# A change to a kernel

A Trainium2 kernel in Tile for eight cores. Each change is traced through the code before it is run; then its result is given, and at the end why.

## The inputs

From the reference program:

~~~python
D_MODEL = 2048
BATCH = 1
SEQ = 256
DEPTH = 1
MEM_LEN = 256
CONV_WIDTH = 1024
CONV_K = 31
SSM_WIDTH = 1024
SSM_GROUP = 16
SSM_GROUPS = SSM_WIDTH // SSM_GROUP
SSM_STATE = 64
XA_HEADS = 4
XA_HEAD_DIM = D_MODEL // XA_HEADS
D_FF = 5632
FFN_K = 3
EPS = 1e-6
DT_MIN = 1e-3
DT_MAX = 1e-1
IN_COLS = 2 * CONV_WIDTH + SSM_WIDTH + 2 * D_MODEL
kernel_name = "griffin_gated_conformer_s5_hybrid"
~~~

The reference program's inputs, by name, type and shape, before any split over the cores:

~~~text
x: bfloat16 [1, 256, 2048]
mem: bfloat16 [1, 256, 2048]
mix_norm_g: bfloat16 [1, 2048]
w_in: bfloat16 [1, 2048, 7168]
conv_dw_w: bfloat16 [1, 31, 1024]
conv_dw_b: bfloat16 [1, 1024]
conv_ln_g: bfloat16 [1, 1024]
conv_ln_b: bfloat16 [1, 1024]
conv_w_pw: bfloat16 [1, 1024, 2048]
ssm_a_re: bfloat16 [1, 64, 64]
ssm_a_im: bfloat16 [1, 64, 64]
ssm_log_dt: bfloat16 [1, 64]
ssm_b_re: bfloat16 [1, 64, 64, 16]
ssm_b_im: bfloat16 [1, 64, 64, 16]
ssm_c_re: bfloat16 [1, 64, 16, 64]
ssm_c_im: bfloat16 [1, 64, 16, 64]
ssm_d: bfloat16 [1, 1024]
ssm_w_glu: bfloat16 [1, 1024, 4096]
w_out: bfloat16 [1, 2048, 2048]
xa_norm_g: bfloat16 [1, 2048]
mem_norm_g: bfloat16 [1, 2048]
xa_w_q: bfloat16 [1, 2048, 2048]
xa_w_kv: bfloat16 [1, 2048, 4096]
xa_w_o: bfloat16 [1, 2048, 2048]
ffn_norm_g: bfloat16 [1, 2048]
ffn_w_up: bfloat16 [1, 2048, 11264]
ffn_dw_w: bfloat16 [1, 3, 11264]
ffn_w_down: bfloat16 [1, 5632, 2048]
final_norm_g: bfloat16 [2048]
~~~

## The kernel

This version passes the check below. Parts that the changes do not touch are left out, as marked.

~~~python
import math
from concourse import mybir
import concourse.bass as bass
from concourse.masks import make_identity
BF = mybir.dt.bfloat16
F = mybir.dt.float32
H = mybir.dt.float16
A = mybir.AluOpType
ACT = mybir.ActivationFunctionType
X = mybir.AxisListType.X
AX = ("core_a", "core_b", "hbm")
G = [list(range(8))]
EPS = 1e-6
MAGIC = 12582912.0
TWO_PI = 6.2831845
S5 = 86016
GW = 123648
HC = 135936
def input_shard_spec():
    return {
        "mem": (None, None, AX),
        "xa_norm_g": (None, AX),
# ... lines 23 to 42 left out
def kernel(tc, ins, outs):
    nc = tc.nc
    V, S, T, P, SY = nc.vector, nc.scalar, nc.tensor, nc.gpsimd, nc.sync
    sync_dep = mybir.DependencyInfo(mybir.DependencyClass.Sync, mybir.DependencyReason.DATA)
    pid = SY.partition_id()
# ... lines 48 to 53 left out
    ):
        def sb(shape, dt, name):
            return pool.tile(shape, dt, name=name)
        def ob(shape, dt, name, off):
            return ov.tile(shape, dt, name=name, offset=off)
        def bank(name, dt=F):
            n = 512 if dt == F else 1024
            return pp.tile([128, n], dt, name=name, tag="bank")
        chain = []
        def wload(out, in_, depth=2):
            d = SY.dma_start(out=out, in_=in_)
            if len(chain) >= depth:
                tc.add_manual_dep(d.ins, chain[-depth].ins.name, sync_dep, reason="pace weights")
            chain.append(d)
            return d
        def wloads(tile, src, parts=2):
            n = tile.shape[1] // parts
            for i in range(parts):
                wload(tile[:, i * n : (i + 1) * n], src[:, i * n : (i + 1) * n])
        def exchange(moves):
            with tc.collective(replica_groups=G, shared_outs=[m[0] for m in moves], sems=1) as cc:
                (r,) = cc.sems
                tot = 0
                for dst, src, kw in moves:
                    tot += cc.remote_dma_broadcast_einops(dst, src, remote_sem=r, **kw)
                cc.wait_inc(r, tot, acquire=[m[0] for m in moves])
# ... lines 80 to 88 left out
        onb = sb([128, 1], BF, "onb")
        V.memset(onb[:], 1.0)
        dmy = sb([128, 1], F, "dmy")
        SY.dma_start(out=xs[:, :, 0:512], in_=xv[:, :, 0:512])
        S.dma_start(out=vecg[:], in_=ins["mix_norm_g"][0].rearrange("(r c) -> r c", c=128))
        SY.dma_start(out=xs[:, :, 512:1024], in_=xv[:, :, 512:1024])
        S.activation(dmy[:], onb[:], ACT.Exp)
        S.dma_start(out=ldt[:], in_=ins["ssm_log_dt"][0].rearrange("(j g) -> j g", g=2))
        SY.dma_start(out=xs[:, :, 1024:1536], in_=xv[:, :, 1024:1536])
        S.dma_start(out=vecs[0:4, :], in_=ins["ssm_a_re"][0].rearrange("(j g) p -> j (g p)", g=2))
        SY.dma_start(out=xs[:, :, 1536:2048], in_=xv[:, :, 1536:2048])
        S.dma_start(out=vecs[4:8, :], in_=ins["ssm_a_im"][0].rearrange("(j g) p -> j (g p)", g=2))
        wv = ins["w_in"][0].rearrange("(k p) c -> p k c", p=128)
        win = ob([128, 16, 896], BF, "win", 0)
        w_ssm, w_ca, w_cb, w_ga, w_gb = (win[:, :, 0:128], win[:, :, 128:256], win[:, :, 256:384], win[:, :, 384:640], win[:, :, 640:896])
        wloads(w_ssm, wv[:, :, bass.ds(2048 + pid * 128, 128)])
        S.dma_start(out=vecs[8:39, :], in_=ins["conv_dw_w"][0])
        for i, nm in enumerate(("ssm_b_re", "ssm_b_im")):
            S.dma_start(out=Bn[:, i], in_=ins[nm][0].rearrange("(j g) p h -> (g p) j h", g=2))
        XAG, MEG, FFG, DWB, SSD, LNG, LNB = 0, 2, 4, 6, 7, 8, 9
        SY.dma_start(out=ms[:], in_=ins["mem"][0].rearrange("(a p) d -> p a d", p=128))
# ... lines 110 to 113 left out
        SY.dma_start(out=xo[:], in_=xv[:, :, bass.ds(pid * 256, 256)])
# ... lines 115 to 127 left out
        idf = sb([128, 128], F, "idf")
# ... lines 129 to 142 left out
        on8 = sb([8, 1], F, "on8")
# ... lines 144 to 153 left out
        idh = sb([128, 128], H, "idh")
# ... lines 155 to 157 left out
        with nc.allow_low_precision("0/1 mask"):
            V.tensor_reduce(mask8[:], idf[:].rearrange("p (g h) -> p g h", h=16), X, A.add)
            V.tensor_reduce(mg2[:], idf[:].rearrange("p (g h) -> p g h", h=64), X, A.add)
        def rsqrt_cols(dst, src, scale):
            V.tensor_scalar(dst, src, scale, EPS, A.mult, A.add)
            P.tensor_tensor(dst, dst, nhalf[0 : dst.shape[0], 0 : dst.shape[1]], A.pow)
        def bcast_cols(col, name, eng=None):
            ps = bank("bc_" + name)
            for a in range(2):
                T.matmul(ps[:, a * 128 : (a + 1) * 128], col[:, a : a + 1].to_broadcast([128, 128]), idf[:], start=True, stop=True)
            t = sb([128, 256], F, "rb_" + name)
            (S.copy if eng is None else eng.tensor_copy)(t[:], ps[:, 0:256])
            return t
        def rstd_bcast(es, name, eng=None):
            ps = bank("ps_" + name)
            for a in range(2):
                T.matmul(ps[:, a : a + 1], es[:, a * 128 : (a + 1) * 128], on8[:], start=True, stop=True)
            col = sb([128, 2], F, "col_" + name)
            rsqrt_cols(col[:], ps[:, 0:2], 1.0 / 2048)
            return bcast_cols(col, name, eng)
        def sumsq_row(sq, name):
            ps = bank("sq_" + name)
            for c in range(2):
                T.matmul(ps[0:1, 0:256], onb[:], sq[:, c, :], start=c == 0, stop=c == 1)
            st = sb([1, 256], F, "st_" + name)
            V.tensor_copy(st[:], ps[0:1, 0:256])
            return st
        def vec_T(src, n, name, copy=True):
            ps = bank("pv_" + name, BF)
            T.transpose(ps[:, 0:n], src[:, :], idb[0:n, 0:n])
            t = sb([128, n], F, "vT_" + name)
            if not copy:
                return t, ps
            V.tensor_copy(t[:], ps[:, 0:n])
            return t
        def proj(w, src, col, ps):
            for k in range(16):
                T.matmul(ps, w[:, k, col : col + 128], src[:, k // 2, k % 2, :], start=k == 0, stop=k == 15)
# ... lines 196 to 199 left out
        dt_, ar, u1, mg, phi, cs, sn, t1, t2, nr, ni, den, zr, zi, k1, fr, k2, t3, t4, mdt = (sc[:, i] for i in range(20))
        def x_chunk(q):
            ptx = bank(f"ptx{q}", BF)
            pv = ptx[:].rearrange("p (k t) -> p k t", k=4)
            for k in range(4):
                for a in range(2):
                    T.transpose(pv[:, k, a * 128 : (a + 1) * 128], xs[:, a, (q * 4 + k) * 128 : (q * 4 + k + 1) * 128], idb[:])
            for k in range(4):
                kc = q * 4 + k
                V.tensor_scalar(xall[:, kc // 2, kc % 2], pv[:, k], vG[:, kc : kc + 1], None, A.mult)
        def x_sq(q2):
            for a in range(2):
                jk = ob([128, 1024], BF, "jk", HC + a * 2048)
                S.activation(jk[:], xs[:, a, q2 * 1024 : (q2 + 1) * 1024], ACT.Square, accum_out=xsq[:, a * 2 + q2 : a * 2 + q2 + 1])
# ... lines 214 to 216 left out
        dgw = ob([128, 31, 128], BF, "dgw", S5 + 29696)
        def dgw_part(k0, k1_):
            P.tensor_tensor(dgw[:, k0:k1_], idb[:].unsqueeze(1).to_broadcast([128, k1_ - k0, 128]), dw2[:, k0:k1_].unsqueeze(2).to_broadcast([128, k1_ - k0, 128]), A.mult)
        def frac(out, u, tmp):
            V.tensor_scalar(tmp, u, MAGIC, MAGIC, A.add, A.subtract)
            V.tensor_tensor(out, u, tmp, A.subtract)
# ... lines 223 to 237 left out
        V.tensor_tensor(mdt, dt_, ar, A.mult)
        V.tensor_scalar(u1, u1, 1.0 / (2 * math.pi), None, A.mult)
        x_chunk(3)
        S.activation(mg, mdt, ACT.Exp)
        x_sq(1)
        frac(phi, u1, k1)
        V.tensor_scalar(t3, phi, 0.25, None, A.add)
        frac(fr, t3, k2)
        V.tensor_tensor(t1, ar, ar, A.mult)
        V.tensor_tensor(t2, ai, ai, A.mult)
        for i in range(2):
            for g in range(2):
                V.tensor_tensor(bd[:, i].rearrange("p (j x) -> p j x", x=160)[:, :, g * 16 : g * 16 + 16], Bn[:, i], mg2[:, g : g + 1].unsqueeze(2).to_broadcast([128, 4, 16]), A.mult)
        V.tensor_tensor(den, t1, t2, A.add)
        V.reciprocal(den, den)
        dgw_part(0, 8)
# ... lines 254 to 258 left out
        S.activation(sn, phi, ACT.Sin, scale=TWO_PI)
        S.activation(cs, fr, ACT.Sin, scale=TWO_PI)
        us = sb([128, 256], H, "us")
        pu = bank("pu")
        proj(w_ssm, xall, 0, pu[:, 0:256])
        ang = ob([128, 4, 256], F, "ang", S5 + 4096)
        kk = ob([128, 4, 256], F, "kk", S5 + 8192)
        tc_ = ob([128, 4, 256], BF, "tc_", S5)
        ts_ = ob([128, 4, 256], BF, "ts_", S5 + 2048)
        hs = ob([128, 4, 256], H, "hs", S5 + 12288 + 2560)
        def table(jp):
            js = slice(2 * jp, 2 * jp + 2)
            for j in (2 * jp, 2 * jp + 1):
                V.tensor_scalar(ang[:, j], tix[:], phi[:, j : j + 1], None, A.mult)
            V.tensor_scalar(kk[:, js], ang[:, js], MAGIC, MAGIC, A.add, A.subtract)
            V.tensor_tensor(kk[:, js], ang[:, js], kk[:, js], A.subtract)
            S.activation(hs[:, js], kk[:, js], ACT.Sin, scale=TWO_PI / 2)
            S.activation(hs[:, js], hs[:, js], ACT.Square, scale=math.sqrt(2.0))
            S.activation(ts_[:, js], kk[:, js], ACT.Sin, scale=TWO_PI)
        table(0)
        rx_ = bcast_cols(xcol, "x", V)
        pwb = bank("pwb", BF)
        for i in range(2):
            for j in range(4):
                T.transpose(pwb[:, (i * 4 + j) * 128 : (i * 4 + j + 1) * 128], bd[:, i, j * 128 : (j + 1) * 128], idb[:])
        WB = ob([128, 8, 128], BF, "WB", S5 + 24576)
        S.activation(WB[:].rearrange("p a b -> p (a b)"), pwb[:], ACT.Copy)
        V.tensor_tensor(us[:], pu[:, 0:256], rx_[:], A.mult)
        table(1)
        vP = vec_T(vecp, 10, "p")
        pt = bank("pt_m", BF)
        ptv = pt[:, 0:512].rearrange("p (c t) -> p c t", c=2)
        for c in range(2):
            for a in range(2):
                T.transpose(ptv[:, c, a * 128 : (a + 1) * 128], ms[:, a, c * 128 : (c + 1) * 128], idb[:])
        zin = ob([128, 2, 4, 256], BF, "zin", S5 + 8192)
        zz = ob([128, 2, 4, 256], BF, "zz", S5 + 12288)
        bu = ob([128, 2, 4, 256], BF, "bu", S5 + 4096)
        tm = ob([128, 4, 4, 256], BF, "tm", S5 + 16384)
        for jp in range(2):
            for i in range(2):
                pb = bank(f"pb{jp}{i}")
                for j in range(2):
                    T.matmul(pb[:, j * 256 : (j + 1) * 256], WB[:, i * 4 + jp * 2 + j, :], us[:], start=True, stop=True)
                S.activation(bu[:, i, 2 * jp : 2 * jp + 2].rearrange("p j t -> p (j t)"), pb[:], ACT.Copy)
        xg = sb([128, 2, 256], H, "xg_m")
        for c in range(2):
            V.tensor_scalar(xg[:, c], ptv[:, c], vP[:, MEG + c : MEG + c + 1], None, A.mult)
        sq = sb([128, 2, 256], BF, "sqt_m")
        S.activation(sq[:], ptv, ACT.Square)
        for jp in range(2):
            js = slice(2 * jp, 2 * jp + 2)
            V.tensor_scalar(tc_[:, js], hs[:, js], -1.0, 1.0, A.mult, A.add)
        dgd = sb([128, 128], BF, "dgd")
        def s5_in(jp):
            js = slice(2 * jp, 2 * jp + 2)
            V.tensor_tensor(tm[:, 0, js], bu[:, 0, js], tc_[:, js], A.mult)
            V.tensor_tensor(tm[:, 3, js], bu[:, 0, js], ts_[:, js], A.mult)
            V.tensor_tensor(tm[:, 1, js], bu[:, 1, js], ts_[:, js], A.mult)
            V.tensor_tensor(tm[:, 2, js], bu[:, 1, js], tc_[:, js], A.mult)
            V.tensor_tensor(zin[:, 0, js], tm[:, 0, js], tm[:, 1, js], A.add)
            V.tensor_tensor(zin[:, 1, js], tm[:, 2, js], tm[:, 3, js], A.subtract)
        def s5_scan(jp):
            for j in (2 * jp, 2 * jp + 1):
                for i in range(2):
                    V.tensor_tensor_scan(zz[:, i, j], mg[:, j : j + 1].to_broadcast([128, 256]), zin[:, i, j], 0.0, A.mult, A.add)
        def s5_out(jp):
            js = slice(2 * jp, 2 * jp + 2)
            V.tensor_tensor(tm[:, 0, js], zz[:, 0, js], tc_[:, js], A.mult)
            V.tensor_tensor(tm[:, 1, js], zz[:, 1, js], ts_[:, js], A.mult)
            V.tensor_tensor(tm[:, 2, js], zz[:, 0, js], ts_[:, js], A.mult)
            V.tensor_tensor(tm[:, 3, js], zz[:, 1, js], tc_[:, js], A.mult)
        s5_in(0)
        pcb = bank("pcb")
        proj(w_cb, xall, 0, pcb[:, 0:256])
        cb = sb([128, 256], F, "cb")
        V.tensor_tensor(cb[:], pcb[:, 0:256], rx_[:], A.mult)
        S.activation(cb[:], cb[:], ACT.Tanh, scale=0.5)
        psm = bank("sq_m")
        for c in range(2):
            T.matmul(psm[0:1, 0:256], onb[:], sq[:, c, :], start=c == 0, stop=c == 1)
        st = sb([1, 256], F, "st_m")
        S.activation(st[:], psm[0:1, 0:256], ACT.Copy)
        mall = ob([128, 8, 2, 256], H, "all_m", 77824)
        es_m = sb([8, 256], F, "es_m")
# ... lines 344 to 351 left out
        V.tensor_tensor(ca[:], pca[:, 0:256], rx_[:], A.mult)
        V.scalar_tensor_tensor(hp[:, 30:286], cb[:], 1.0, ca[:], A.add, A.mult)
        gt = sb([128, 2, 2, 256], F, "gt")
        def gate(i, w, c):
            pg = bank(f"pg{i}{c}")
            proj(w, xall, c * 128, pg[:, 0:256])
            V.tensor_tensor(gt[:, i, c], pg[:, 0:256], rx_[:], A.mult)
            S.activation(gt[:, i, c], gt[:, i, c], ACT.Tanh, scale=0.5)
        pwc = bank("pwc", BF)
        cdv = cd[:].rearrange("p i g s -> p i (g s)")
        for i in range(2):
            for j in range(4):
                T.transpose(pwc[:, (i * 4 + j) * 128 : (i * 4 + j + 1) * 128], cdv[:, i, j * 128 : (j + 1) * 128], idb[:])
        WCr = ob([128, 2, 4, 128], BF, "WCr", HC + 10240)
        S.activation(WCr[:].rearrange("p i j c -> p (i j c)"), pwc[:], ACT.Copy)
        P.tensor_tensor(ni, mg, sn, A.mult)
        P.tensor_tensor(nr, mg, cs, A.mult)
# ... lines 369 to 377 left out
        WC = ob([128, 12, 128], BF, "WC", S5 + 26624)
# ... lines 379 to 388 left out
        P.tensor_tensor(wct[:, 1], WCr[:, 1], zrb, A.mult)
        P.tensor_tensor(WC[:, 4:8], wct[:, 0], wct[:, 1], A.add)
        V.tensor_scalar(dgd[:], idb[:], vP[:, SSD : SSD + 1], None, A.mult)
        s5_out(0)
        gate(0, w_ga, 0)
        pcv = bank("pcv")
        for k in range(31):
            T.matmul(pcv[:, 0:256], dgw[:, k], hp[:, k : k + 256], start=k == 0, stop=k == 30)
        s5_in(1)
        s5_scan(1)
        gate(0, w_ga, 1)
        hc = sb([128, 256], H, "hc")
        V.tensor_scalar(hc[:], pcv[:, 0:256], vP[:, DWB : DWB + 1], None, A.add)
        hsq = sb([128, 256], BF, "hsq")
        S.activation(hsq[:], hc[:], ACT.Square)
        phs = bank("phs")
        T.matmul(phs[0:1, 0:256], onh[:], hc[:], start=True, stop=True)
        T.matmul(phs[0:1, 256:512], onb[:], hsq[:], start=True, stop=True)
        hst = sb([1, 512], F, "hst")
        S.activation(hst[:], phs[0:1, :], ACT.Copy)
        hes = sb([8, 512], F, "hes")
        exchange([(hes[:], hst[:], dict(repeat="R p f -> S (R p) f"))])
        V.tensor_tensor(tm[:, 0, 2:4], zz[:, 0, 2:4], tc_[:, 2:4], A.mult)
        V.tensor_tensor(tm[:, 1, 2:4], zz[:, 1, 2:4], ts_[:, 2:4], A.mult)
        V.tensor_tensor(tm[:, 2, 2:4], zz[:, 0, 2:4], ts_[:, 2:4], A.mult)
        V.tensor_tensor(tm[:, 3, 2:4], zz[:, 1, 2:4], tc_[:, 2:4], A.mult)
        py = bank("py")
        T.matmul(py[:, 0:256], dgd[:], us[:], start=True, stop=False)
        for j in range(4):
            for q, w in enumerate((0, 8, 4, 4)):
                T.matmul(py[:, 0:256], WC[:, w + j, :], tm[:, q, j], start=False, stop=(j == 3 and q == 3))
        y = sb([128, 256], H, "y")
        S.activation(y[:], py[:, 0:256], ACT.Gelu_apprx_tanh)
        S.activation(dmy[:], onb[:], ACT.Silu)
        yall = ob([128, 8, 256], H, "yall", HC + 4096)
        exchange([(yall[:], y[:], dict(repeat="R p f -> S p R f"))])
        rm_ = rstd_bcast(es_m, "m", V)
        gate(1, w_gb, 0)
        d3 = sb([3, 11, 128], BF, "d3")
        d3f = d3[:].rearrange("k t c -> k (t c)")
        for src, dst, n in ((0, 0, 704), (5632 + 640, 704, 64), (5632, 768, 640)):
            SY.dma_start(out=d3f[:, dst : dst + n], in_=ins["ffn_dw_w"][0, :, bass.ds(src + pid * 704, n)])
        gq = sb([4, 512], BF, "gq")
        SY.dma_start(out=gq[:], in_=ins["final_norm_g"].rearrange("(q f) -> q f", q=4))
        wout = ob([128, 16, 256], BF, "wout", S5)
        wloads(wout, ins["w_out"][0].rearrange("(k p) c -> p k c", p=128))
        wloads(wkv[:, :, 256:512], kvv[:, :, bass.ds(2048 + pid * 256, 256)])
        wo = ob([128, 16, 256], BF, "wo", S5 + 8192)
        wloads(wo, ins["xa_w_o"][0].rearrange("(k p) c -> p k c", p=128))
        kvT = sb([128, 2, 2, 256], H, "kvT")
        KA = ob([128, 8, 2, 256], H, "KA", 45056)
        VA = ob([128, 8, 2, 256], H, "VA", 45056 + 8192)
        def kv_proj(i, c):
            pk = bank(f"pk{i}{c}")
            proj(wkv, mall, i * 256 + c * 128, pk[:, 0:256])
            V.tensor_tensor(kvT[:, i, c], pk[:, 0:256], rm_[:], A.mult)
        kvT = sb([128, 2, 2, 256], H, "kvT")
        KA = ob([128, 8, 2, 256], H, "KA", 45056)
        VA = ob([128, 8, 2, 256], H, "VA", 45056 + 8192)
        def kv_proj(i, c):
            pk = bank(f"pk{i}{c}")
            proj(wkv, mall, i * 256 + c * 128, pk[:, 0:256])
            V.tensor_tensor(kvT[:, i, c], pk[:, 0:256], rm_[:], A.mult)
        phc = bank("phc")
        for a in range(4):
            T.matmul(phc[:, a : a + 1], hes[:, a * 128 : (a + 1) * 128], on8k[:], start=True, stop=True)
        lc = sb([128, 8], F, "lc")
        S.activation(lc[:, 4:6], phc[:, 0:2], ACT.Square)
        V.scalar_tensor_tensor(lc[:, 2:4], lc[:, 4:6], -1.0, phc[:, 2:4], A.mult, A.add)
        V.tensor_scalar(lc[:, 2:4], lc[:, 2:4], 0.0, EPS, A.max, A.add)
        P.tensor_tensor(lc[:, 2:4], lc[:, 2:4], nhalf[:], A.pow)
        V.tensor_tensor(lc[:, 6:8], phc[:, 0:2], lc[:, 2:4], A.mult)
# ... lines 461 to 474 left out
        yb = ob([128, 2, 256], F, "yb", S5 + 18432)
        ya = ob([128, 2, 256], F, "ya", S5 + 16384)
        mix = sb([128, 2, 256], H, "mix")
        mall2 = ob([128, 2, 8, 256], H, "mall2", 69632)
        for c in range(2):
# ... lines 480 to 484 left out
            for r in range(8):
                T.matmul(pga[:, 0:256], wgl[:, r, c * 128 : (c + 1) * 128], yall[:, r], start=r == 0, stop=r == 7)
            V.scalar_tensor_tensor(yb[:, c], tgb[:, c], 1.0, pga[:, 0:256], A.add, A.mult)
            V.scalar_tensor_tensor(yb[:, c], gt[:, 1, c], 1.0, yb[:, c], A.add, A.mult)
            pya = bank(f"pya{c}")
            for r in range(8):
                T.matmul(pya[:, 0:256], wpw[:, r, c * 128 : (c + 1) * 128], hl[:, r], start=r == 0, stop=r == 7)
            V.scalar_tensor_tensor(ya[:, c], gt[:, 0, c], 1.0, pya[:, 0:256], A.add, A.mult)
            V.scalar_tensor_tensor(mix[:, c], yb[:, c], 0.5, ya[:, c], A.mult, A.add)
            exchange([(mall2[:, c], mix[:, c], dict(repeat="R p f -> S p R f"))])
        pxo = bank("pxo", BF)
        pxv = pxo[:, 0:512].rearrange("p (c t) -> p c t", c=2)
# ... lines 497 to 499 left out
        xT = sb([128, 2, 256], BF, "xT")
        S.activation(xT[:], pxv, ACT.Copy)
        WqT = ob([128, 16, 2, 128], BF, "WqT", 45056 + 16384)
        for q in range(4):
# ... lines 504 to 509 left out
        for hp_ in range(2):
            for kt in range(2):
                pm = bank(f"pm{kt}{hp_}")
                for hh in range(2):
                    h = hp_ * 2 + hh
                    for d in range(4):
                        T.matmul(pm[:, hh * 256 : (hh + 1) * 256], WqT[:, h * 4 + d, kt, :], KA[:, h * 2 + d // 2, d % 2, :], start=d == 0, stop=d == 3)
                S.activation(Mt[:, kt, hp_ * 512 : (hp_ + 1) * 512], pm[:], ACT.Copy, scale=512 ** -0.5)
        upv = ins["ffn_w_up"][0].rearrange("(k p) c -> p k c", p=128)
        wupa = ob([128, 16, 640], BF, "wupa", 0)
        for k2_ in range(8):
            ks = slice(k2_ * 2, k2_ * 2 + 2)
            wload(wupa[:, ks], upv[:, ks, bass.ds(pid * 704, 640)])
        x2 = ob([128, 2, 256], F, "x2", GW + 0)
        x2g = ob([128, 2, 256], H, "x2g", GW + 2048)
        sq2 = ob([128, 2, 256], BF, "sq2", GW + 3072)
        pw0 = [bank("pwo0"), bank("pwo1")]
        for c in range(2):
            for m in range(2):
                for r in range(8):
                    T.matmul(pw0[m][:, 0:256], wout[:, 2 * r + c, m * 128 : (m + 1) * 128], mall2[:, c, r], start=(c == 0 and r == 0), stop=(c == 1 and r == 7))
        for m in range(2):
            V.scalar_tensor_tensor(x2[:, m], pw0[m][:, 0:256], 0.5, xT[:, m], A.mult, A.add)
# ... lines 533 to 557 left out
        pe = sb([128, 256], F, "pe")
        S.activation(pe[:], pa[:, 0:256], ACT.Exp, bias=sm[:, 3:4], scale=sm[:, 1:2], accum_out=sm[:, 4:5])
        V.reciprocal(sm[:, 5:6], sm[:, 4:5])
        ph = sb([128, 256], H, "ph")
        V.tensor_scalar(ph[:], pe[:], sm[:, 5:6], None, A.mult)
        ppt = bank("ppt", H)
        for mt in range(2):
            T.transpose(ppt[:, mt * 128 : (mt + 1) * 128], ph[:, mt * 128 : (mt + 1) * 128], idh[:])
        PT = sb([128, 2, 128], H, "PT")
        V.tensor_copy(PT[:].rearrange("p m t -> p (m t)"), ppt[:, 0:256])
        PA = ob([128, 4, 2, 2, 128], H, "PA", S5 + 14336 + 8192 + 8320)
        exchange([(PA[:].rearrange("p h a m t -> p (h a) m t"), PT[:], dict(repeat="R p m t -> S p R m t"))])
        pd3 = bank("pd3", BF)
        for t in range(11):
            T.transpose(pd3[:, t * 4 : t * 4 + 3], d3[:, t, :], idb[0:3, 0:3])
        dw3 = sb([128, 11, 4], F, "dw3")
        V.tensor_copy(dw3[:, :, 0:3], pd3[:, 0:44].rearrange("p (t k) -> p t k", k=4)[:, :, 0:3])
        sel4 = sb([4, 4, 16], BF, "sel4")
        V.tensor_copy(sel4[:], idf[0:4, 0:4].unsqueeze(2).to_broadcast([4, 4, 16]))
        pgf = bank("pgf")
        T.matmul(pgf[0:64, :], sel4[:].rearrange("q b p -> q (b p)"), gq[:], start=True, stop=True)
        gF = ob([64, 512], F, "gF", HC + 14336)
        S.activation(gF[:], pgf[0:64, :], ACT.Copy)
        idg = sb([64, 16], F, "idg")
        V.tensor_reduce(idg[:], idf[0:64, 0:64].rearrange("k (q p) -> k p q", q=4), X, A.add)
        tokm = sb([64, 4, 16], F, "tokm")
        V.tensor_scalar(tokm[:], idg[:].unsqueeze(1).to_broadcast([64, 4, 16]), 1.0 / 2048, None, A.mult)
        VO = ob([128, 8, 256], H, "VO", 77824 + 4096)
        for h in range(4):
            pvo = bank(f"pvo{h}")
            for mt in range(2):
                for d in range(4):
                    T.matmul(pvo[:, mt * 256 : (mt + 1) * 256], VA[:, h * 2 + d // 2, d % 2, mt * 128 : (mt + 1) * 128], wo[:, h * 4 + d, :], start=d == 0, stop=d == 3)
            (S.copy if h % 2 == 0 else V.tensor_copy)(VO[:, h * 2 : h * 2 + 2].rearrange("p m c -> p (m c)"), pvo[:])
        wupb = ob([128, 16, 768], BF, "wupb", 20480)
        wload(wupb[:, :, 0:64], upv[:, :, bass.ds(pid * 704 + 640, 64)])
        wload(wupb[:, :, 64:128], upv[:, :, bass.ds(5632 + 640 + pid * 704, 64)])
        for k2_ in range(8):
            ks = slice(k2_ * 2, k2_ * 2 + 2)
            wload(wupb[:, ks, 128:768], upv[:, ks, bass.ds(5632 + pid * 704, 640)])
        wdn = ob([128, 6, 2048], BF, "wdn", 45056)
        wload(wdn[0:64, 5], ins["ffn_w_down"][0, 640:704])
        for k in range(5):
            for c in range(2):
                wload(wdn[:, k, c * 1024 : (c + 1) * 1024], ins["ffn_w_down"][0, k * 128 : (k + 1) * 128, c * 1024 : (c + 1) * 1024])
        x3 = ob([128, 2, 256], F, "x3", GW + 4096)
        x3g = ob([128, 2, 256], BF, "x3g", GW + 6144)
        x3h = ob([128, 2, 256], H, "x3h", GW + 7168)
        sq3 = ob([128, 2, 256], BF, "sq3", GW + 8192)
        x3a = ob([128, 2, 8, 256], BF, "x3a", S5)
        for c in range(2):
            px = bank(f"px{c}")
            for hm in range(8):
                T.matmul(px[:, 0:256].rearrange("p (a t) -> p a t", a=2), VO[:, hm, c * 128 : (c + 1) * 128], PA[:, hm // 2, :, hm % 2, :], start=hm == 0, stop=hm == 7)
            V.tensor_tensor(x3[:, c], px[:, 0:256], x2[:, c], A.add)
            V.tensor_scalar(x3g[:, c], x3[:, c], vP[:, FFG + c : FFG + c + 1], None, A.mult)
            S.activation(sq3[:, c], x3[:, c], ACT.Square)
            exchange([(x3a[:, c], x3g[:, c], dict(repeat="R p f -> S p R f"))])
        st3 = sumsq_row(sq3, "x3")
        es3 = sb([8, 256], F, "es3")
        exchange([(es3[:], st3[:], dict(repeat="R p f -> S (R p) f"))])
        V.tensor_copy(x3h[:], x3[:])
        px3 = bank("px3", H)
        x3t = ob([128, 2, 256], H, "x3t", GW + 9216)
        for a in range(2):
            for c in range(2):
                T.transpose(px3[:, (a * 2 + c) * 128 : (a * 2 + c + 1) * 128], x3h[:, c].rearrange("p (i a) -> p a i", a=2)[:, a], idh[:])
        S.activation(x3t[:].rearrange("p a c -> p (a c)"), px3[:, 0:512], ACT.Copy)
        act = ob([128, 6, 256], BF, "act", S5 + 8192)
        sg = ob([128, 6, 256], BF, "sg", S5 + 11264)
        val5 = sb([64, 256], BF, "val5")
        r3 = None
        for n, j in enumerate((0, 1, 2, 3, 4, 5, 6, 7, 8, 9, 10)):
            pj = bank(f"pj{j}")
            wj = wupa[:, :, j * 128 : (j + 1) * 128] if j < 5 else wupb[:, :, (j - 5) * 128 : (j - 4) * 128]
            for c in range(2):
                for r in range(8):
# ... lines 635 to 639 left out
            cv = pool.tile([128, 256], F, name="cv", tag="cv", bufs=2)
            V.tensor_scalar(cv[:], ub[:, 2:258], dw3[:, j, 2 : 3], None, A.mult)
            V.scalar_tensor_tensor(cv[:], ub[:, 1:257], dw3[:, j, 1 : 2], cv[:], A.mult, A.add)
            V.scalar_tensor_tensor(cv[:], ub[:, 0:256], dw3[:, j, 0 : 1], cv[:], A.mult, A.add)
            if j < 5:
                S.activation(sg[:, j], cv[:], ACT.Silu)
            elif j == 5:
                S.activation(sg[0:64, 5], cv[0:64], ACT.Silu)
                V.tensor_copy(val5[:], cv[64:128])
                V.tensor_tensor(act[0:64, 5], sg[0:64, 5], val5[:], A.mult)
            else:
                V.tensor_tensor(act[:, j - 6], sg[:, j - 6], cv[:], A.mult)
        part = ob([128, 2, 2048], H, "part", 69632)
        frx = ob([64, 2, 8, 512], H, "frx", 69632 + 8192)
        fall = ob([64, 2, 8, 512], BF, "fall", 0)
        order = (5, 0, 1, 2, 3, 4)
        def down(a):
            pf = [bank(f"pf{a}{q}") for q in range(4)]
            for n, j in enumerate(order):
                kk_ = 64 if j == 5 else 128
                for q in range(4):
                    T.matmul(pf[q][:], act[0:kk_, j].rearrange("p (i a) -> p a i", a=2)[:, a], wdn[0:kk_, j, q * 512 : (q + 1) * 512], start=n == 0, stop=n == 5)
            for q in range(4):
                (V.tensor_copy if q % 2 == 0 else S.copy)(part[:, a, q * 512 : (q + 1) * 512], pf[q][:])
            own = part[:, a, bass.ds(pidv * 256, 256)]
            V.tensor_tensor(own, own, x3t[:, a], A.add)
            exchange([(frx[:, a], part[:, a], dict(rearrange="R (S p) (q f) -> S (q p) R f", sizes=dict(p=16, q=4)))])
        ov_ = outs[0][0].rearrange("(s p a) (q f) -> a q p s f", s=8, a=2, q=4)
        def finish_half(a):
            pz = bank(f"pz{a}")
            for r in range(8):
                T.matmul(pz[0:64, :], idh[0:64, 0:64], frx[:, a, r], start=r == 0, stop=r == 7)
            fs = sb([64, 4], F, f"fs{a}")
            junk = pool.tile([64, 512], BF, name="junk", tag="junk", bufs=1)
            S.activation(junk[:], pz[0:64, :], ACT.Square, accum_out=fs[:, 0:1])
            pn = bank(f"pn{a}")
            T.matmul(pn[0:64, 0:1], tokm[:].rearrange("k q p -> k (q p)"), fs[:, 0:1], start=True, stop=True)
            rsqrt_cols(fs[:, 2:3], pn[0:64, 0:1], 1.0)
            fo = sb([64, 512], BF, f"fo{a}")
            V.scalar_tensor_tensor(fo[:], pz[0:64, :], fs[:, 2:3], gF[:], A.mult, A.mult)
            exchange([(fall[:, a], fo[:], dict(repeat="R p f -> S p R f"))])
            for q in range(4):
                SY.dma_start(out=ov_[a, q], in_=fall[q * 16 : q * 16 + 16, a])
        down(0)
        down(1)
        finish_half(0)
        finish_half(1)
~~~

## The check

Each version is built for the chip and then run in the instruction-level simulator with its race detector on. The run must end, and the outputs must be finite and agree with the reference within bounds. A version can fail by a data race, a semaphore race, a deadlock, NaN or inf, wrong values, a read of memory that it has not written, or a refusal by the build. The simulator fills memory that was never written with NaN and refuses most reads of bytes that still belong to an earlier tile. Tile gives a tile its slot at its first write; tiles of one tag take their slots in the order in which the code first writes them, while other ready work may be reordered; a deadlock over slots is found when the kernel is built.

## Change 1, to the kernel above

~~~diff
--- before.py
+++ after.py
@@ -60,8 +60,10 @@
             n = 512 if dt == F else 1024
             return pp.tile([128, n], dt, name=name, tag="bank")
         chain = []
-        def wload(out, in_, depth=2):
+        def wload(out, in_, depth=2, after=None):
             d = SY.dma_start(out=out, in_=in_)
+            if after is not None:
+                tc.add_manual_dep(d.ins, after.ins.name, sync_dep, reason="leave the queue to an exchange")
             if len(chain) >= depth:
                 tc.add_manual_dep(d.ins, chain[-depth].ins.name, sync_dep, reason="pace weights")
             chain.append(d)
@@ -166,7 +168,7 @@
             for a in range(2):
                 T.matmul(ps[:, a * 128 : (a + 1) * 128], col[:, a : a + 1].to_broadcast([128, 128]), idf[:], start=True, stop=True)
             t = sb([128, 256], F, "rb_" + name)
-            (S.copy if eng is None else eng.tensor_copy)(t[:], ps[:, 0:256])
+            (S.copy if eng is None or eng is S else eng.tensor_copy)(t[:], ps[:, 0:256])
             return t
         def rstd_bcast(es, name, eng=None):
             ps = bank("ps_" + name)
@@ -238,8 +240,8 @@
         V.tensor_tensor(mdt, dt_, ar, A.mult)
         V.tensor_scalar(u1, u1, 1.0 / (2 * math.pi), None, A.mult)
         x_chunk(3)
+        x_sq(1)
         S.activation(mg, mdt, ACT.Exp)
-        x_sq(1)
         frac(phi, u1, k1)
         V.tensor_scalar(t3, phi, 0.25, None, A.add)
         frac(fr, t3, k2)
@@ -272,10 +274,13 @@
                 V.tensor_scalar(ang[:, j], tix[:], phi[:, j : j + 1], None, A.mult)
             V.tensor_scalar(kk[:, js], ang[:, js], MAGIC, MAGIC, A.add, A.subtract)
             V.tensor_tensor(kk[:, js], ang[:, js], kk[:, js], A.subtract)
+        def table_act(jp):
+            js = slice(2 * jp, 2 * jp + 2)
             S.activation(hs[:, js], kk[:, js], ACT.Sin, scale=TWO_PI / 2)
             S.activation(hs[:, js], hs[:, js], ACT.Square, scale=math.sqrt(2.0))
             S.activation(ts_[:, js], kk[:, js], ACT.Sin, scale=TWO_PI)
         table(0)
+        table_act(0)
         rx_ = bcast_cols(xcol, "x", V)
         pwb = bank("pwb", BF)
         for i in range(2):
@@ -295,21 +300,16 @@
         zz = ob([128, 2, 4, 256], BF, "zz", S5 + 12288)
         bu = ob([128, 2, 4, 256], BF, "bu", S5 + 4096)
         tm = ob([128, 4, 4, 256], BF, "tm", S5 + 16384)
+        pbs = [bank(f"pb{n}") for n in range(4)]
         for jp in range(2):
             for i in range(2):
-                pb = bank(f"pb{jp}{i}")
                 for j in range(2):
-                    T.matmul(pb[:, j * 256 : (j + 1) * 256], WB[:, i * 4 + jp * 2 + j, :], us[:], start=True, stop=True)
-                S.activation(bu[:, i, 2 * jp : 2 * jp + 2].rearrange("p j t -> p (j t)"), pb[:], ACT.Copy)
-        xg = sb([128, 2, 256], H, "xg_m")
-        for c in range(2):
-            V.tensor_scalar(xg[:, c], ptv[:, c], vP[:, MEG + c : MEG + c + 1], None, A.mult)
-        sq = sb([128, 2, 256], BF, "sqt_m")
-        S.activation(sq[:], ptv, ACT.Square)
+                    T.matmul(pbs[jp * 2 + i][:, j * 256 : (j + 1) * 256], WB[:, i * 4 + jp * 2 + j, :], us[:], start=True, stop=True)
         for jp in range(2):
-            js = slice(2 * jp, 2 * jp + 2)
-            V.tensor_scalar(tc_[:, js], hs[:, js], -1.0, 1.0, A.mult, A.add)
-        dgd = sb([128, 128], BF, "dgd")
+            for i in range(2):
+                (V.tensor_copy if jp == 0 and i == 1 else S.copy)(bu[:, i, 2 * jp : 2 * jp + 2].rearrange("p j t -> p (j t)"), pbs[jp * 2 + i][:])
+            if jp == 0:
+                table_act(1)
         def s5_in(jp):
             js = slice(2 * jp, 2 * jp + 2)
             V.tensor_tensor(tm[:, 0, js], bu[:, 0, js], tc_[:, js], A.mult)
@@ -328,7 +328,15 @@
             V.tensor_tensor(tm[:, 1, js], zz[:, 1, js], ts_[:, js], A.mult)
             V.tensor_tensor(tm[:, 2, js], zz[:, 0, js], ts_[:, js], A.mult)
             V.tensor_tensor(tm[:, 3, js], zz[:, 1, js], tc_[:, js], A.mult)
+        V.tensor_scalar(tc_[:, 0:2], hs[:, 0:2], -1.0, 1.0, A.mult, A.add)
         s5_in(0)
+        xg = sb([128, 2, 256], H, "xg_m")
+        for c in range(2):
+            V.tensor_scalar(xg[:, c], ptv[:, c], vP[:, MEG + c : MEG + c + 1], None, A.mult)
+        sq = sb([128, 2, 256], BF, "sqt_m")
+        S.activation(sq[:], ptv, ACT.Square)
+        V.tensor_scalar(tc_[:, 2:4], hs[:, 2:4], -1.0, 1.0, A.mult, A.add)
+        dgd = sb([128, 128], BF, "dgd")
         pcb = bank("pcb")
         proj(w_cb, xall, 0, pcb[:, 0:256])
         cb = sb([128, 256], F, "cb")
@@ -357,6 +365,7 @@
             proj(w, xall, c * 128, pg[:, 0:256])
             V.tensor_tensor(gt[:, i, c], pg[:, 0:256], rx_[:], A.mult)
             S.activation(gt[:, i, c], gt[:, i, c], ACT.Tanh, scale=0.5)
+        gate(0, w_ga, 0)
         pwc = bank("pwc", BF)
         cdv = cd[:].rearrange("p i g s -> p i (g s)")
         for i in range(2):
@@ -390,10 +399,12 @@
         P.tensor_tensor(WC[:, 4:8], wct[:, 0], wct[:, 1], A.add)
         V.tensor_scalar(dgd[:], idb[:], vP[:, SSD : SSD + 1], None, A.mult)
         s5_out(0)
-        gate(0, w_ga, 0)
         pcv = bank("pcv")
         for k in range(31):
             T.matmul(pcv[:, 0:256], dgw[:, k], hp[:, k : k + 256], start=k == 0, stop=k == 30)
+        pme = bank("pme")
+        for a in range(2):
+            T.matmul(pme[:, a : a + 1], es_m[:, a * 128 : (a + 1) * 128], on8[:], start=True, stop=True)
         s5_in(1)
         s5_scan(1)
         gate(0, w_ga, 1)
@@ -401,6 +412,8 @@
         V.tensor_scalar(hc[:], pcv[:, 0:256], vP[:, DWB : DWB + 1], None, A.add)
         hsq = sb([128, 256], BF, "hsq")
         S.activation(hsq[:], hc[:], ACT.Square)
+        colm = sb([128, 2], F, "colm")
+        rsqrt_cols(colm[:], pme[:, 0:2], 1.0 / 2048)
         phs = bank("phs")
         T.matmul(phs[0:1, 0:256], onh[:], hc[:], start=True, stop=True)
         T.matmul(phs[0:1, 256:512], onb[:], hsq[:], start=True, stop=True)
@@ -422,14 +435,12 @@
         S.activation(dmy[:], onb[:], ACT.Silu)
         yall = ob([128, 8, 256], H, "yall", HC + 4096)
         exchange([(yall[:], y[:], dict(repeat="R p f -> S p R f"))])
-        rm_ = rstd_bcast(es_m, "m", V)
-        gate(1, w_gb, 0)
         d3 = sb([3, 11, 128], BF, "d3")
         d3f = d3[:].rearrange("k t c -> k (t c)")
         for src, dst, n in ((0, 0, 704), (5632 + 640, 704, 64), (5632, 768, 640)):
             SY.dma_start(out=d3f[:, dst : dst + n], in_=ins["ffn_dw_w"][0, :, bass.ds(src + pid * 704, n)])
-        gq = sb([4, 512], BF, "gq")
-        SY.dma_start(out=gq[:], in_=ins["final_norm_g"].rearrange("(q f) -> q f", q=4))
+        gq = sb([8, 256], BF, "gq")
+        SY.dma_start(out=gq[:], in_=ins["final_norm_g"].rearrange("(q f) -> q f", q=8))
         wout = ob([128, 16, 256], BF, "wout", S5)
         wloads(wout, ins["w_out"][0].rearrange("(k p) c -> p k c", p=128))
         wloads(wkv[:, :, 256:512], kvv[:, :, bass.ds(2048 + pid * 256, 256)])
@@ -449,6 +460,8 @@
             pk = bank(f"pk{i}{c}")
             proj(wkv, mall, i * 256 + c * 128, pk[:, 0:256])
             V.tensor_tensor(kvT[:, i, c], pk[:, 0:256], rm_[:], A.mult)
+        rm_ = bcast_cols(colm, "m", S)
+        gate(1, w_gb, 0)
         phc = bank("phc")
         for a in range(4):
             T.matmul(phc[:, a : a + 1], hes[:, a * 128 : (a + 1) * 128], on8k[:], start=True, stop=True)
@@ -490,7 +503,7 @@
             for r in range(8):
                 T.matmul(pya[:, 0:256], wpw[:, r, c * 128 : (c + 1) * 128], hl[:, r], start=r == 0, stop=r == 7)
             V.scalar_tensor_tensor(ya[:, c], gt[:, 0, c], 1.0, pya[:, 0:256], A.add, A.mult)
-            V.scalar_tensor_tensor(mix[:, c], yb[:, c], 0.5, ya[:, c], A.mult, A.add)
+            mix_i = V.scalar_tensor_tensor(mix[:, c], yb[:, c], 0.5, ya[:, c], A.mult, A.add)
             exchange([(mall2[:, c], mix[:, c], dict(repeat="R p f -> S p R f"))])
         pxo = bank("pxo", BF)
         pxv = pxo[:, 0:512].rearrange("p (c t) -> p c t", c=2)
@@ -519,7 +532,7 @@
         wupa = ob([128, 16, 640], BF, "wupa", 0)
         for k2_ in range(8):
             ks = slice(k2_ * 2, k2_ * 2 + 2)
-            wload(wupa[:, ks], upv[:, ks, bass.ds(pid * 704, 640)])
+            wload(wupa[:, ks], upv[:, ks, bass.ds(pid * 704, 640)], after=mix_i if k2_ == 0 else None)
         x2 = ob([128, 2, 256], F, "x2", GW + 0)
         x2g = ob([128, 2, 256], H, "x2g", GW + 2048)
         sq2 = ob([128, 2, 256], BF, "sq2", GW + 3072)
@@ -564,7 +577,7 @@
         for mt in range(2):
             T.transpose(ppt[:, mt * 128 : (mt + 1) * 128], ph[:, mt * 128 : (mt + 1) * 128], idh[:])
         PT = sb([128, 2, 128], H, "PT")
-        V.tensor_copy(PT[:].rearrange("p m t -> p (m t)"), ppt[:, 0:256])
+        pt_i = V.tensor_copy(PT[:].rearrange("p m t -> p (m t)"), ppt[:, 0:256])
         PA = ob([128, 4, 2, 2, 128], H, "PA", S5 + 14336 + 8192 + 8320)
         exchange([(PA[:].rearrange("p h a m t -> p (h a) m t"), PT[:], dict(repeat="R p m t -> S p R m t"))])
         pd3 = bank("pd3", BF)
@@ -572,16 +585,16 @@
             T.transpose(pd3[:, t * 4 : t * 4 + 3], d3[:, t, :], idb[0:3, 0:3])
         dw3 = sb([128, 11, 4], F, "dw3")
         V.tensor_copy(dw3[:, :, 0:3], pd3[:, 0:44].rearrange("p (t k) -> p t k", k=4)[:, :, 0:3])
-        sel4 = sb([4, 4, 16], BF, "sel4")
-        V.tensor_copy(sel4[:], idf[0:4, 0:4].unsqueeze(2).to_broadcast([4, 4, 16]))
+        sel8 = sb([8, 16, 8], BF, "sel8")
+        V.tensor_copy(sel8[:], idf[0:8, 0:8].unsqueeze(1).to_broadcast([8, 16, 8]))
         pgf = bank("pgf")
-        T.matmul(pgf[0:64, :], sel4[:].rearrange("q b p -> q (b p)"), gq[:], start=True, stop=True)
-        gF = ob([64, 512], F, "gF", HC + 14336)
-        S.activation(gF[:], pgf[0:64, :], ACT.Copy)
-        idg = sb([64, 16], F, "idg")
-        V.tensor_reduce(idg[:], idf[0:64, 0:64].rearrange("k (q p) -> k p q", q=4), X, A.add)
-        tokm = sb([64, 4, 16], F, "tokm")
-        V.tensor_scalar(tokm[:], idg[:].unsqueeze(1).to_broadcast([64, 4, 16]), 1.0 / 2048, None, A.mult)
+        T.matmul(pgf[:, 0:256], sel8[:].rearrange("q p b -> q (p b)"), gq[:], start=True, stop=True)
+        gF = ob([128, 256], F, "gF", HC + 14336)
+        S.activation(gF[:], pgf[:, 0:256], ACT.Copy)
+        idg = sb([128, 16], F, "idg")
+        V.tensor_reduce(idg[:], idf[:].rearrange("k (p q) -> k p q", q=8), X, A.add)
+        tokm = sb([128, 16, 8], F, "tokm")
+        V.tensor_scalar(tokm[:], idg[:].unsqueeze(2).to_broadcast([128, 16, 8]), 1.0 / 2048, None, A.mult)
         VO = ob([128, 8, 256], H, "VO", 77824 + 4096)
         for h in range(4):
             pvo = bank(f"pvo{h}")
@@ -590,16 +603,13 @@
                     T.matmul(pvo[:, mt * 256 : (mt + 1) * 256], VA[:, h * 2 + d // 2, d % 2, mt * 128 : (mt + 1) * 128], wo[:, h * 4 + d, :], start=d == 0, stop=d == 3)
             (S.copy if h % 2 == 0 else V.tensor_copy)(VO[:, h * 2 : h * 2 + 2].rearrange("p m c -> p (m c)"), pvo[:])
         wupb = ob([128, 16, 768], BF, "wupb", 20480)
-        wload(wupb[:, :, 0:64], upv[:, :, bass.ds(pid * 704 + 640, 64)])
+        wload(wupb[:, :, 0:64], upv[:, :, bass.ds(pid * 704 + 640, 64)], after=pt_i)
         wload(wupb[:, :, 64:128], upv[:, :, bass.ds(5632 + 640 + pid * 704, 64)])
-        for k2_ in range(8):
+        def wupb_part(k2_, after=None):
             ks = slice(k2_ * 2, k2_ * 2 + 2)
-            wload(wupb[:, ks, 128:768], upv[:, ks, bass.ds(5632 + pid * 704, 640)])
-        wdn = ob([128, 6, 2048], BF, "wdn", 45056)
-        wload(wdn[0:64, 5], ins["ffn_w_down"][0, 640:704])
-        for k in range(5):
-            for c in range(2):
-                wload(wdn[:, k, c * 1024 : (c + 1) * 1024], ins["ffn_w_down"][0, k * 128 : (k + 1) * 128, c * 1024 : (c + 1) * 1024])
+            wload(wupb[:, ks, 128:768], upv[:, ks, bass.ds(5632 + pid * 704, 640)], after=after)
+        wupb_part(0)
+        wupb_part(1)
         x3 = ob([128, 2, 256], F, "x3", GW + 4096)
         x3g = ob([128, 2, 256], BF, "x3g", GW + 6144)
         x3h = ob([128, 2, 256], H, "x3h", GW + 7168)
@@ -613,16 +623,32 @@
             V.tensor_scalar(x3g[:, c], x3[:, c], vP[:, FFG + c : FFG + c + 1], None, A.mult)
             S.activation(sq3[:, c], x3[:, c], ACT.Square)
             exchange([(x3a[:, c], x3g[:, c], dict(repeat="R p f -> S p R f"))])
-        st3 = sumsq_row(sq3, "x3")
+        pq3 = bank("pq3")
+        for c in range(2):
+            T.matmul(pq3[0:1, 0:256], onb[:], sq3[:, c, :], start=c == 0, stop=c == 1)
+        st3 = sb([1, 256], F, "st_x3")
+        st_i = S.activation(st3[:], pq3[0:1, 0:256], ACT.Copy)
         es3 = sb([8, 256], F, "es3")
         exchange([(es3[:], st3[:], dict(repeat="R p f -> S (R p) f"))])
-        V.tensor_copy(x3h[:], x3[:])
+        for k2_ in range(2, 8):
+            wupb_part(k2_, st_i if k2_ == 2 else None)
+        wdn = ob([128, 6, 2048], BF, "wdn", 45056)
+        wload(wdn[0:64, 5], ins["ffn_w_down"][0, 640:704])
+        for k in range(5):
+            for c in range(2):
+                wload(wdn[:, k, c * 1024 : (c + 1) * 1024], ins["ffn_w_down"][0, k * 128 : (k + 1) * 128, c * 1024 : (c + 1) * 1024])
+        for c in range(2):
+            V.tensor_copy(x3h[:, c].rearrange("p (a s t) -> p s a t", a=2, s=8), x3[:, c].rearrange("p (s a t) -> p s a t", s=8, a=2))
         px3 = bank("px3", H)
         x3t = ob([128, 2, 256], H, "x3t", GW + 9216)
         for a in range(2):
             for c in range(2):
-                T.transpose(px3[:, (a * 2 + c) * 128 : (a * 2 + c + 1) * 128], x3h[:, c].rearrange("p (i a) -> p a i", a=2)[:, a], idh[:])
+                T.transpose(px3[:, (a * 2 + c) * 128 : (a * 2 + c + 1) * 128], x3h[:, c, a * 128 : (a + 1) * 128], idh[:])
         S.activation(x3t[:].rearrange("p a c -> p (a c)"), px3[:, 0:512], ACT.Copy)
+        def perm(ap):
+            return ap.rearrange("p (a s t) -> p s a t", a=2, s=8)
+        def nat(ap):
+            return ap.rearrange("p (s a t) -> p s a t", s=8, a=2)
         act = ob([128, 6, 256], BF, "act", S5 + 8192)
         sg = ob([128, 6, 256], BF, "sg", S5 + 11264)
         val5 = sb([64, 256], BF, "val5")
@@ -646,40 +672,42 @@
             elif j == 5:
                 S.activation(sg[0:64, 5], cv[0:64], ACT.Silu)
                 V.tensor_copy(val5[:], cv[64:128])
-                V.tensor_tensor(act[0:64, 5], sg[0:64, 5], val5[:], A.mult)
+                V.tensor_tensor(perm(act[0:64, 5]), nat(sg[0:64, 5]), nat(val5[:]), A.mult)
             else:
-                V.tensor_tensor(act[:, j - 6], sg[:, j - 6], cv[:], A.mult)
+                V.tensor_tensor(perm(act[:, j - 6]), nat(sg[:, j - 6]), nat(cv[:]), A.mult)
         part = ob([128, 2, 2048], H, "part", 69632)
-        frx = ob([64, 2, 8, 512], H, "frx", 69632 + 8192)
-        fall = ob([64, 2, 8, 512], BF, "fall", 0)
+        frx = ob([128, 2, 8, 256], H, "frx", 69632 + 8192)
+        fall = ob([128, 2, 8, 256], BF, "fall", 0)
         order = (5, 0, 1, 2, 3, 4)
         def down(a):
             pf = [bank(f"pf{a}{q}") for q in range(4)]
             for n, j in enumerate(order):
                 kk_ = 64 if j == 5 else 128
                 for q in range(4):
-                    T.matmul(pf[q][:], act[0:kk_, j].rearrange("p (i a) -> p a i", a=2)[:, a], wdn[0:kk_, j, q * 512 : (q + 1) * 512], start=n == 0, stop=n == 5)
+                    T.matmul(pf[q][:], act[0:kk_, j, a * 128 : (a + 1) * 128], wdn[0:kk_, j, q * 512 : (q + 1) * 512], start=n == 0, stop=n == 5)
             for q in range(4):
                 (V.tensor_copy if q % 2 == 0 else S.copy)(part[:, a, q * 512 : (q + 1) * 512], pf[q][:])
             own = part[:, a, bass.ds(pidv * 256, 256)]
             V.tensor_tensor(own, own, x3t[:, a], A.add)
-            exchange([(frx[:, a], part[:, a], dict(rearrange="R (S p) (q f) -> S (q p) R f", sizes=dict(p=16, q=4)))])
-        ov_ = outs[0][0].rearrange("(s p a) (q f) -> a q p s f", s=8, a=2, q=4)
+            exchange([(frx[:, a], part[:, a], dict(rearrange="R (S p) (q f) -> S (p q) R f", sizes=dict(p=16, q=8)))])
+        ov_ = outs[0][0].rearrange("(s a p) (q f) -> a (p q) s f", s=8, a=2, q=8)
         def finish_half(a):
-            pz = bank(f"pz{a}")
-            for r in range(8):
-                T.matmul(pz[0:64, :], idh[0:64, 0:64], frx[:, a, r], start=r == 0, stop=r == 7)
-            fs = sb([64, 4], F, f"fs{a}")
-            junk = pool.tile([64, 512], BF, name="junk", tag="junk", bufs=1)
-            S.activation(junk[:], pz[0:64, :], ACT.Square, accum_out=fs[:, 0:1])
+            f4 = ob([128, 4, 256], H, "f4", S5 + 22528 + a * 6144)
+            f2 = ob([128, 2, 256], H, "f2", S5 + 24576 + a * 6144)
+            fz = ob([128, 256], F, "fz", S5 + 25600 + a * 6144)
+            V.tensor_tensor(f4[:], frx[:, a, 0:4], frx[:, a, 4:8], A.add)
+            V.tensor_tensor(f2[:], f4[:, 0:2], f4[:, 2:4], A.add)
+            V.tensor_tensor(fz[:], f2[:, 0], f2[:, 1], A.add)
+            fs = sb([128, 4], F, f"fs{a}")
+            junk = ob([128, 256], BF, "junk", S5 + 26624 + a * 6144)
+            S.activation(junk[:], fz[:], ACT.Square, accum_out=fs[:, 0:1])
             pn = bank(f"pn{a}")
-            T.matmul(pn[0:64, 0:1], tokm[:].rearrange("k q p -> k (q p)"), fs[:, 0:1], start=True, stop=True)
-            rsqrt_cols(fs[:, 2:3], pn[0:64, 0:1], 1.0)
-            fo = sb([64, 512], BF, f"fo{a}")
-            V.scalar_tensor_tensor(fo[:], pz[0:64, :], fs[:, 2:3], gF[:], A.mult, A.mult)
+            T.matmul(pn[:, 0:1], tokm[:].rearrange("k p q -> k (p q)"), fs[:, 0:1], start=True, stop=True)
+            rsqrt_cols(fs[:, 2:3], pn[:, 0:1], 1.0)
+            fo = ob([128, 256], BF, f"fo{a}", S5 + 27136 + a * 6144)
+            V.scalar_tensor_tensor(fo[:], fz[:], fs[:, 2:3], gF[:], A.mult, A.mult)
             exchange([(fall[:, a], fo[:], dict(repeat="R p f -> S p R f"))])
-            for q in range(4):
-                SY.dma_start(out=ov_[a, q], in_=fall[q * 16 : q * 16 + 16, a])
+            SY.dma_start(out=ov_[a], in_=fall[:, a])
         down(0)
         down(1)
         finish_half(0)
~~~

### Trace

1. Hunks in order.
   - `wload`: optional `after` dependency.
   - `bcast_cols`: `S` accepted as engine.
   - `x_sq(1)` moves before the Exp of `mg`.
   - `table` loses its Sin/Square work to `table_act`.
   - Four banks `pb0..pb3` replace one at a time; `table_act(1)` sits between the `bu` copies.
   - `tc_` splits around `s5_in(0)`; `xg`, `sq`, `dgd` move after it.
   - `gate(0, w_ga, 0)` moves up.
   - `pme`, `colm` replace `rstd_bcast`; `rm_` and `gate(1, w_gb, 0)` move down.
   - `gq`, `sel8`, `gF`, `idg`, `tokm` go from 4 to 8 column blocks.
   - Weight loads get `mix_i`, `pt_i`, `st_i`; `wdn` moves down.
   - `x3h`, `act` are permuted; `frx`, `fall`, `finish_half` use 128 partitions.

2. `after`: does any added edge point backward? `mix_i` (its last value is c=1), `pt_i` and `st_i` are each created above the load that names them. The producers need earlier loads only (`wout`, `wo`, `wgl`, `wpw` among them), not `wupa` or the late `wupb` parts. The edges run forward in the code, so no cycle forms.

3. Banks around the S5 input, in order: `pu`, `bc_x`, `pwb`, `pv_p`, `pt_m`, `pb0..pb3`, `pcb`. The pool depth is in left-out lines; PSUM has eight banks. The `pb` matmuls read `us`, whose write reads `pu`, so `pu` has been read before then. `bc_x`, `pwb` and `pv_p` have readers that need no `pb`. `pt_m` stays until `xg` and `sq`, giving five live banks with the four `pb`, and `pcb` as sixth. Two matmuls with `start=True` in one bank use disjoint columns and do not accumulate; the Trainium skill's PSUM page says `first_mm` clears bits, not data.

4. Overlay bytes, relative to S5: `tc_` 0–2048, `ts_` 2048–4096, `ang` and `bu` 4096–8192, `kk` and `zin` 8192–12288, `zz` 12288–16384, `hs` 14848–16896, `tm` 16384–24576. Does `bu` destroy something that the delayed `table_act(1)` needs? It overlaps only `ang`, whose last reader is the `kk` arithmetic of `table(1)`, above. `kk[:, 2:4]` is read by `table_act(1)` above the first `zin` write. Both hold.

5. `hs[:, 3]` is bytes 16384–16896, exactly `tm[:, 0, 0]`. The code now writes `tm[:, 0, 0:2]` in `s5_in(0)` before `V.tensor_scalar(tc_[:, 2:4], hs[:, 2:4], ...)`. Is the last read of `hs` lost or blocked? `tm` gets its place at its first write, which must wait for `hs` to be released after all its accessors. The late `tc_` read needs `table_act(1)`, which needs `kk` and the Scalar work above; none of it needs `tm` or `zin`. It is therefore ready work that can be placed ahead of the blocked `tm` write. The cost is time: `s5_in(0)` is delayed until that read. A strict program order on Vector would instead make it a cycle over slots, so this remains the main risk.

6. `s5_in(0)` itself reads `tc_[:, 0:2]`, `ts_[:, 0:2]` and `bu[:, :, 0:2]`, from `hs[:, 0:2]`, `table_act(0)` and the jp=0 copies. All bytes are produced above. `s5_in(1)` is much later, after `tc_[:, 2:4]`, `table_act(1)` and the jp=1 copies.

7. `pme`: reads `es_m` and `on8`. The exchange that fills `es_m` is in left-out lines near its declaration; no guess is made. Its two single-column matmuls do not accumulate. `rsqrt_cols(colm[:], pme[:, 0:2], ...)` reads PSUM on Vector, then GpSimd touches only SBUF (`colm` and `nhalf`), as required.

8. `rm_` is a free name in `kv_proj`. Between the old and new positions only definitions, loads and tile calls stand, no call of `kv_proj`. The delayed gate reads `win` (0–28672); its overlay successors there, `wupa` and `wupb`, are written later. `eng is S` selects `S.copy`, legal from PSUM.

9. Gains and token sums: `sel8` reshaped has column p*8+q selecting row q, so `pgf[p*8+q]` is gain block q, width 256. `idg[k, p]` is 1 for k//8 == p; `tokm` repeats it over q with factor 1/2048. So `pn[p*8+q]` sums the eight blocks of one token: 8·256 = 2048 columns, matching the divisor.

10. Token order: `act` position is a*128 + s*16 + t for token s*32 + a*16 + t. First: s=0, a=0, t=0 goes 0 to 0. Middle: token 53 is s=1, a=1, t=5, position 149. Last: 255 goes to 255. `x3h` uses the same map, and its transposes take slices of 128, so `x3t[:, a]` matches the rows of `pf`. The output view `(s a p)` inverts it. In `a (p q) s f`, p steps 2048 and q steps 256, so 16·8 merges to 128 steps of 256.

11. The exchange rearrange gives receiver S partition p*8+q, 8 senders, f = 256, which is the shape of `frx[:, a]`. `frx` is 2·8·256·2 = 8192 bytes at 77824, ending at 86016 = S5. `fall` shrinks to 8192 bytes at 0, over dead `wupa`.

12. Operands: `perm` has three free dims (8, 2, 16); the skill's page on DVE scalar operands mentions three 3-D patterns for one tensor-tensor layout, and three free dims fit if the partition is not counted. Inputs `sg`, `val5`, `cv` start at partition 0.

13. `finish_half`: for a=0, `f4` 22528–24576, `f2` –25600, `fz` –26624, `junk` –27136, `fo` –27648; a=1 adds 6144, ending at 33792, below GW − S5 = 37632. The overlap with `PA` (30848–34944) follows its last reader, the `px` matmuls. Fp16 tree sums of eight terms add only small rounding, and `fz` is fp32. `fs[:, 0:1]` and `[:, 2:3]` are written before they are read.

14. `wdn` 45056–69632 follows the readers of `KA`, `VA` and `WqT`. `wupb_part` covers 0, 1, then 2 to 7, eight pieces, all above their matmuls.

15. Weighing: the index maps, shapes and banks close. The riskiest access is the `tm` write before the last `hs` read; the independence of `tc_[:, 2:4]` from `tm` closes it, through reordering of ready work. The forecast is a pass, with a slot deadlock there as the leading alternative.

Verdict before the run: it passes the check (chance of passing: 66 in 100).

### Result

The version deadlocked.

~~~text
concourse.bass_interp.DeadlockException: Deadlock detected!
Tile tm_370 (needed by I-391, InstTensorTensor from kernel.py::315) is waiting for a slot of tag 'offset=102400 bytes=8192 bufs=1 align_bytes=32' of pool 'ov' (bufs=1); live tiles on the bytes of that tag's free slots: hs_329.
Tile wout_639 (needed by I-640, InstDMACopy from kernel.py::64) is waiting for a slot of tag 'offset=86016 bytes=8192 bufs=1 align_bytes=32' of pool 'ov' (bufs=1); live tiles on the bytes of that tag's free slots: bu_369, tc__327, ts__328.
If tiles on the same bytes must be live at the same time, give one of them other bytes, for example with offset= or a larger ring window.
Core 0, ins I-392, InstTensorTensor from kernel.py::316 deadlocked waiting for instruction I-391, InstTensorTensor from kernel.py::315 to start in instruction I-392
Core 0, ins I-393, InstTensorTensor from kernel.py::317 deadlocked waiting for instruction I-392, InstTensorTensor from kernel.py::316 to start in instruction I-393
Core 0, ins I-394, InstTensorTensor from kernel.py::318 deadlocked waiting for instruction I-393, InstTensorTensor from kernel.py::317 to start in instruction I-394
Core 0, ins I-395, InstTensorTensor from kernel.py::319 deadlocked waiting for instruction I-391, InstTensorTensor from kernel.py::315 to complete in instruction I-395
Core 0, ins I-395, InstTensorTensor from kernel.py::319 deadlocked waiting for instruction I-393, InstTensorTensor from kernel.py::317 to complete in instruction I-395
Core 0, ins I-395, InstTensorTensor from kernel.py::319 deadlocked waiting for instruction I-394, InstTensorTensor from kernel.py::318 to start in instruction I-395
Core 0, ins I-396, InstTensorTensor from kernel.py::320 deadlocked waiting for instruction I-394, InstTensorTensor from kernel.py::318 to complete in instruction I-396
Core 0, ins I-396, InstTensorTensor from kernel.py::320 deadlocked waiting for instruction I-392, InstTensorTensor from kernel.py::316 to complete in instruction I-396
[cut]
~~~

## Trying a fix

Step 5: the message's tm_370, at offset 102400 = S5 + 16384, is first written by I-391, line 315, and waits for hs_329, whose last read the change put below s5_in(0). Lifting that read above mends it; wout_639's wait follows. The message is cut.

~~~diff
--- before.py
+++ after.py
@@ -330,4 +330,5 @@
             V.tensor_tensor(tm[:, 3, js], zz[:, 1, js], tc_[:, js], A.mult)
         V.tensor_scalar(tc_[:, 0:2], hs[:, 0:2], -1.0, 1.0, A.mult, A.add)
+        V.tensor_scalar(tc_[:, 2:4], hs[:, 2:4], -1.0, 1.0, A.mult, A.add)
         s5_in(0)
         xg = sb([128, 2, 256], H, "xg_m")
@@ -336,5 +337,4 @@
         sq = sb([128, 2, 256], BF, "sqt_m")
         S.activation(sq[:], ptv, ACT.Square)
-        V.tensor_scalar(tc_[:, 2:4], hs[:, 2:4], -1.0, 1.0, A.mult, A.add)
         dgd = sb([128, 128], BF, "dgd")
         pcb = bank("pcb")
~~~

Every read of hs now precedes the first write of tm, and its inputs from table_act(1) need neither tm nor zin. No bytes or banks are added. The later scan into zz also finds hs released. What remains is a fault hidden behind the build, most likely in the new frx exchange layout or the left-out overlays of the last phase; the printed maps and offsets close, so a pass is the likelier end. Chance of passing: 77 in 100.

The patched version passed the check.

The run confirms that lifting the second `tc_` line removes the deadlock, and that the rest of the change passes in the simulator; the patched version was not run on a chip. It cures the fault. It gives up part of the change: `s5_in(0)` again stands on Vector behind the read of `hs[:, 2:4]`, which waits for the Scalar work of `table_act(1)`, an order that the overlap of `hs` and `tm` imposed anyway. Other bytes for `hs` would also do, but the left-out lines decide which are free.

## Why change 1 failed

Of tiles placed by offset that overlap, Tile keeps the first writes in program order, and each waits for the last use of the tiles written earlier on its bytes. Here the write waits for a read that stands behind it on the same engine. Before the change both `tc_` reads of `hs` stood above `s5_in(0)`, so `hs` was released without anything that needed `tm`.

On a chip nothing is at stake: the version that failed never became a program.

On a chip. The build stops while the instructions are being ordered, so no program exists and nothing reaches a chip.

The trace in hindsight. Step 5 found the bytes and both lines, then closed the suspicion with "It is therefore ready work that can be placed ahead of the blocked `tm` write." That read "may be reordered" as a guarantee that the scheduler would rescue the order. Nothing printed gives one, and the step's own last sentence, that strict order on Vector "would instead make it a cycle over slots", described the outcome.

The operands' independence was checked and holds. The place of the last `hs` read after the write that needs its bytes was called the main risk and then set aside, and step 15 rested the pass on the same unproved reordering.

Step 6's claim that the bytes read by `s5_in(0)` are all produced above holds, but the missing item was the place for its output.

To carry over. When a change moves the first write of an overlay tile above the last use of an older tile on the same bytes, add up the offsets. If both run on one engine whose order is fixed, as in a `tc.manual_schedule` region, or if that use needs something that itself waits for the write, treat the pair as a slot cycle. Permission to reorder ready work does not guarantee that the older tile's use goes first.
